# A change to a kernel

A Trainium2 kernel in Tile for eight cores. Each change is traced through the code before it is run; then its result is given, and at the end why.

## The inputs

From the reference program:

~~~python
D_MODEL = 1024
BATCH = 1
SEQ = 256
DEPTH = 2
D_FF = 2816
D_MIX = D_MODEL
POOL_CH = D_MIX // 2
POOL_WINDOWS = (2, 4, 8, 16)
POOL_GROUPS = len(POOL_WINDOWS)
POOL_GC = POOL_CH // POOL_GROUPS
CONV_CH = D_MIX - POOL_CH
CONV_WIDTH = 31
AB_IN = POOL_CH + 2 * CONV_CH
SGU_CH = D_MIX
SGU_HEADS = 8
SGU_HC = SGU_CH // SGU_HEADS
CHUNK = 128
N_EVEN = (DEPTH + 1) // 2
N_ODD = DEPTH // 2
EPS = 1e-6
kernel_name = "hybrid_pool_conv_sgu_macaron"
_drawn_inputs = setup_float32
def setup_float32(seed: int = 0) -> dict:
    key = jax.random.key(0)
    ks = iter(jax.random.split(key, 32))
    def nrm(shape, scale):
        return jax.random.normal(next(ks), shape, jnp.float32) * scale
    def gain(shape):
        return 1.0 + nrm(shape, 0.05)
    return {
        "x": nrm((BATCH, SEQ, D_MODEL), 1.0),
        "ffn1_norm": gain((DEPTH, D_MODEL)),
        "ffn1_w_in": nrm((DEPTH, D_MODEL, 2 * D_FF), D_MODEL ** -0.5),
        "ffn1_w_out": nrm((DEPTH, D_FF, D_MODEL), D_FF ** -0.5),
        "mix_norm": gain((DEPTH, D_MODEL)),
        "ffn2_norm": gain((DEPTH, D_MODEL)),
        "ffn2_w_in": nrm((DEPTH, D_MODEL, 2 * D_FF), D_MODEL ** -0.5),
        "ffn2_w_out": nrm((DEPTH, D_FF, D_MODEL), D_FF ** -0.5),
        "ab_w_in": nrm((N_EVEN, D_MODEL, AB_IN), D_MODEL ** -0.5),
        "pool_w": nrm((N_EVEN, POOL_GROUPS, POOL_GC, POOL_GC), POOL_GC ** -0.5),
        "pool_b": nrm((N_EVEN, POOL_GROUPS, POOL_GC), 0.02),
        "pool_scale": 0.5 + nrm((N_EVEN, POOL_CH), 0.05),
        "conv_w": nrm((N_EVEN, CONV_WIDTH, CONV_CH), CONV_WIDTH ** -0.5),
        "conv_b": nrm((N_EVEN, CONV_CH), 0.02),
        "conv_ln_g": gain((N_EVEN, CONV_CH)),
        "conv_ln_b": nrm((N_EVEN, CONV_CH), 0.02),
        "ab_w_out": nrm((N_EVEN, D_MIX, D_MODEL), D_MIX ** -0.5),
        "sgu_w_in": nrm((N_ODD, D_MODEL, 2 * SGU_CH), D_MODEL ** -0.5),
        "sgu_ln_g": gain((N_ODD, SGU_CH)),
        "sgu_ln_b": nrm((N_ODD, SGU_CH), 0.02),
        "sgu_w": nrm((N_ODD, SGU_HEADS, CHUNK, CHUNK), CHUNK ** -0.5),
        "sgu_b": 1.0 + nrm((N_ODD, SGU_HEADS, CHUNK), 0.05),
        "sgu_w_out": nrm((N_ODD, SGU_CH, D_MODEL), SGU_CH ** -0.5),
        "final_norm": gain((D_MODEL,)),
    }
def setup_float32(seed=0):
    import zlib
    import numpy as np
    out = dict(_drawn_inputs(seed))
    spreads = {}
    factors = {'pool_b': 7.805,
     'conv_b': 3.172,
     'conv_ln_b': 6.462,
     'sgu_ln_g': 3.727,
     'sgu_ln_b': 8.0,
     'sgu_b': 3.485}
    for name, (base, spread) in spreads.items():
        noise = np.random.default_rng([zlib.crc32(name.encode()), seed]).standard_normal(out[name].shape)
        drawn = base * np.exp(spread * noise) if base else spread * noise
        out[name] = __import__('jax').numpy.asarray(drawn.astype(out[name].dtype))
    for name, factor in factors.items():
        out[name] = (out[name] * factor).astype(out[name].dtype)
    return out
def setup_inputs():
    return {k: jnp.asarray(v).astype(jnp.bfloat16) for k, v in setup_float32(0).items()}
~~~

## The kernel

This version passes the check below. Parts that the changes do not touch are left out, as marked.

~~~python
import ml_dtypes
import numpy as np
import concourse.bass as bass
from concourse import mybir
EIGHT = ("core_a", "core_b", "hbm")
BF = mybir.dt.bfloat16
F32 = mybir.dt.float32
AF = mybir.ActivationFunctionType
OP = mybir.AluOpType
D, FF, FS = 1024, 2816, 352
MT = [128, 128, 96]
EPS = 1e-6
WINDOWS = (2, 4, 8, 16)
def input_shard_spec():
    return {
# ... lines 16 to 19 left out
        "sgu_ln_g": (None, EIGHT),
        "sgu_ln_b": (None, EIGHT),
        "sgu_b": (None, EIGHT, None),
        "conv_w": (None, None, EIGHT),
        "conv_b": (None, EIGHT),
        "conv_ln_g": (None, EIGHT),
        "conv_ln_b": (None, EIGHT),
        "pool_w": (None, ("core_a", "core_b"), "hbm", None),
        "pool_b": (None, ("core_a", "core_b"), None),
        "pool_scale": (None, ("core_a", "core_b")),
    }
def band_matrices():
    t = np.arange(128)
    out = np.zeros((4, 128, 3, 128), np.float32)
    for g, w in enumerate(WINDOWS):
        for tt in range(128):
            lo = max(0, tt - w + 1)
            out[g, lo : tt + 1, 0, tt] = 1.0 / min(tt + 1, w)
            out[g, lo : tt + 1, 1, tt] = 1.0 / w
            for s in range(tt - w + 1, 0):
                out[g, 128 + s, 2, tt] = 1.0 / w
# ... lines 41 to 43 left out
def kernel(tc, ins, outs):
# ... lines 45 to 49 left out
    sel_np = np.tile(np.eye(16, dtype=np.float32), (8, 1))
    st2_np = np.tile(np.eye(64, dtype=np.float32), (2, 1)) * 0.5
    const_d = nc.inline_tensor(
        np.concatenate([np.eye(128, dtype=np.float32), sel_np, 0.5 * sel_np, st2_np], axis=1).astype(npbf),
        name="k_consts")
    band_d = nc.inline_tensor(band_matrices().astype(npbf), name="k_bands")
# ... lines 56 to 62 stand in the diff
            for l in range(6):
                for n in range(2):
                    recv_a2a[h, l, n] = P.tile([128, 512], BF, name=f"ra{h}{l}{n}")
                    recv_ag[h, l, n] = P.tile([128, 128, 4], BF, name=f"rg{h}{l}{n}")
                    shared += [recv_a2a[h, l, n][:], recv_ag[h, l, n][:]]
                recv_rt[h, l] = P.tile([128, 1], F32, name=f"rt{h}{l}")
                shared.append(recv_rt[h, l][:])
            for m in range(2):
                recv_st[h, m] = P.tile([128, 8, 6], F32, name=f"rs{h}{m}")
                shared.append(recv_st[h, m][:])
        n_cc = 2 * (6 * 5 + 2)
        xt = [P.tile([128, D], BF, name=f"xt{h}") for h in range(2)]
# ... lines 75 to 80 left out
        prm0 = P.tile([40, 128], BF, name="prm0")
        prm1 = P.tile([32, 128], BF, name="prm1")
        band = P.tile([128, 3, 128], BF, name="band")
        win, wout = {}, {}
        for l in (0, 2, 3, 5):
            win[l] = P.tile([128, 8, 2, FS], BF, name=f"win{l}")
            wout[l] = P.tile([128, 3, D], BF, name=f"wout{l}")
        wab = P.tile([128, 8, 192], BF, name="wab")
        wabo_p = P.tile([128, D], BF, name="wabo_p")
        wabo_c = P.tile([64, D], BF, name="wabo_c")
        poolw = P.tile([64, 128], BF, name="poolw")
        wsg = P.tile([128, 8, 2, 128], BF, name="wsg")
# ... lines 93 to 96 left out
        convb_row = P.tile([1, 64], BF, name="convb_row")
        ones_col = P.tile([128, 1], BF, name="ones_col")
        ones_row = P.tile([1, 128], BF, name="ones_row")
        warm = P.tile([128, 512], BF, name="warm")
        mhalf = P.tile([128, 1], F32, name="mhalf")
        gvA = P.tile([128, 16], F32, name="gvA")
        gvec = P.tile([128, 40], F32, name="gvec")
        gv1 = P.tile([128, 32], F32, name="gv1")
        pbh = P.tile([128, 1], F32, name="pbh")
        gbuf = P.tile([128, 288], BF, name="gbuf")
        cdiag = P.tile([128, 16, 64], BF, name="cdiag")
        wT = P.tile([128, 128], BF, name="wT")
        tsg = P.tile([128, 128], F32, name="tsg")
        junk = P.tile([128, 1], F32, name="junk")
        SP = nc.sync
        ACT = nc.scalar
        def ffn_src(l):
            i, nm = {0: (0, "ffn1"), 2: (0, "ffn2"), 3: (1, "ffn1"), 5: (1, "ffn2")}[l]
            return ins[nm + "_w_in"][i], ins[nm + "_w_out"][i]
        def dma(o, i):
            return SP.dma_start(out=o, in_=i)
        def load_win(l, k):
            src = ffn_src(l)[0][k * 128:(k + 1) * 128, :].rearrange("p (g f) -> p g f", g=2)
            return dma(win[l][:, k, :, :], src[:, :, bass.ds(pid * FS, FS)])
        def load_wout(l, j):
            m = MT[j]
            return dma(wout[l][:m, j, :], ffn_src(l)[1][j * 128:j * 128 + m, :])
        def load_wab(lo, sec):
            src = ins["ab_w_in"][0].rearrange("(k p) f -> p k f", p=128)
            return dma(wab[:, :, lo:lo + 64], src[:, :, bass.ds(pid * 64 + sec, 64)])
        def loads_for(l):
            th = []
            if l == 4:
                src = ins["sgu_w_in"][0].rearrange("(k p) (g f) -> p k g f", p=128, g=2)
                for k in range(8):
                    th.append(lambda k=k: dma(wsg[:, k, :, :], src[:, k, :, bass.ds(pid * 128, 128)]))
                th.append(lambda: dma(wsgo[:], ins["sgu_w_out"][0]))
                th.append(lambda: dma(sgw[:], ins["sgu_w"][0, 0]))
                th.append(lambda: dma(sgb_row[:], ins["sgu_b"][0]))
                th.append(lambda: dma(sgbb[:], ins["sgu_ln_b"][0, :].partition_broadcast(128)))
            else:
                for k in range(8):
                    th.append(lambda k=k: load_win(l, k))
                for j in range(3):
# ... lines 141 to 159 stand in the diff
                return gvA[:, o:o + 8]
            o = {1: 0, 2: 16, 4: 8, 5: 24, 6: 32}[l]
            return gvec[:, o:o + 8]
        with tc.manual_schedule(engines={E.PE, E.DVE, E.Activation, E.Pool, E.SP}), \
                tc.collective(replica_groups=groups, shared_outs=shared, sems=n_cc) as cc:
            sem_i = [0]
# ... lines 166 to 168 left out
            def a2a(dst, src):
                s = next_sem()
                inc = cc.remote_dma_broadcast_einops(
                    dst[:], src[:], remote_sem=s, rearrange="R (S p) f -> S (R p) f")
# ... lines 173 to 176 left out
                cc.wait_inc(s, inc, acquire=[dst[:]])
            def rsqrt(src, m, tagn):
                r = W.tile([m, 1], F32, name="rs" + tagn, tag="rs" + tagn, bufs=4)
                nc.gpsimd.tensor_tensor(r[:], src, mhalf[:m, :], OP.pow)
                return r
# ... lines 182 to 189 stand in the diff
            nc.vector.memset(mhalf[:], -0.5)
            nc.vector.memset(ones_col[:], 1.0 / 1024.0)
            nc.vector.memset(ones_row[:], 1.0)
            nc.vector.memset(prm1[:], 0.0)
            nc.vector.memset(gbuf[:], 0.0)
            nc.vector.memset(junk[:], 0.0)
            ACT.activation(junk[:], mhalf[:], AF.Silu)
            for k in range(8):
                load_win(0, k)
            dma(xt[1][:], ins["x"][0, 128:256, :])
            for j in range(3):
# ... lines 201 to 224 stand in the diff
                    nc.tensor.matmul(pw[:, :cols], warm[:, 0:128], warm[:, :cols], start=True, stop=True)
            def prm_setupA():
                pt = psum("u", [128, 16], BF)
                nc.tensor.transpose(pt[:], prmA[:, :], ident[0:16, 0:16])
                nc.vector.tensor_copy(gvA[:], pt[:])
            def prm_setup0():
                pt = psum("u", [128, 40], BF)
                nc.tensor.transpose(pt[:], prm0[:, :], ident[0:40, 0:40])
                nc.vector.tensor_copy(gvec[:], pt[:])
            def prm_setup1():
                pt = psum("u", [128, 32], BF)
                nc.tensor.transpose(pt[:], prm1[:, :], ident[0:32, 0:32])
                nc.vector.tensor_copy(gv1[:], pt[:])
                nc.vector.tensor_scalar(pbh[:], gv1[:, 0:1], 0.5, None, OP.mult)
                nc.vector.tensor_tensor(
                    cdiag[:], st2.unsqueeze(1).to_broadcast([128, 16, 64]),
                    gv1[:, 16:32].unsqueeze(2).to_broadcast([128, 16, 64]), OP.mult)
            def start(h):
                ss = W.tile([128, 1], F32, name="ss")
                sq = W.tile([128, D], BF, name="sqs", bufs=1)
                ACT.activation(sq[:], xt[h][:], AF.Square, accum_out=ss[:])
                pts = []
                for n, tag in ((0, "sel"), (1, "o1")):
                    xn[h, 0, n] = P.tile([128, 128, 4], BF, name=f"xn0{h}{n}")
                    pt = psum(tag, [128, 4, 128], BF)
                    pts.append(pt)
                    for b in range(4):
                        nc.tensor.transpose(pt[:, b, :], xt[h][:, (4 * n + b) * 128:(4 * n + b + 1) * 128], ident)
                nc.vector.tensor_tensor(
                    xn[h, 0, 0][:].rearrange("p t k -> p k t"), pts[0][:],
                    G(0)[:, 0:4].unsqueeze(2).to_broadcast([128, 4, 128]), OP.mult)
                nc.vector.tensor_tensor(
                    xn[h, 0, 1][:].rearrange("p t k -> p k t"), pts[1][:],
                    G(0)[:, 4:8].unsqueeze(2).to_broadcast([128, 4, 128]), OP.mult)
                ms = W.tile([128, 1], F32, name="ms1")
                nc.vector.tensor_scalar(ms[:], ss[:], 1.0 / D, EPS, OP.mult, OP.add)
                rtok[h, 0] = rsqrt(ms[:], 128, "1")
            def start_own():
                pt = psum("sel", [128, 8, 32], BF)
# ... lines 264 to 268 left out
            def out_steps(h, l, parts):
                po = {}
                def mm(j, last):
                    lhs, rhs = parts(j)
                    for n in range(2):
                        if j == 0:
                            po[n] = psum(f"o{n}", [128, 512])
                        m_ = nc.tensor.matmul(po[n][:], lhs, rhs[:, n * 512:(n + 1) * 512],
                                              start=j == 0, stop=last)
                        if last:
                            sb = W.tile([128, 512], BF, name=f"part{h}{n}")
                            if n == 0:
                                ACT.copy(sb[:], po[n][:])
# ... lines 282 to 288 stand in the diff
                sl = sel[1.0 if l in (1, 4) else 0.5]
                def p1(n):
                    if n == 0:
                        st["xnew"] = P.tile([128, 8, 16], F32, name=f"xr{h}{l}")
                        st["sq"] = W.tile([128, 8, 16], BF, name="sq")
                    xnew = st["xnew"]
                    ks = slice(4 * n, 4 * n + 4)
                    pss = psum("sel", [128, 4, 16])
                    for b in range(4):
                        nc.tensor.matmul(pss[:, b, :], recv_a2a[h, l, n][:, b * 128:(b + 1) * 128],
                                         sl, start=True, stop=True)
                    nc.vector.tensor_tensor(xnew[:, ks, :], xres[h][:, ks, :], pss[:], OP.add)
                    xs = P.tile([128, 16, 4], BF, name=f"xsend{h}{l}{n}")
                    nc.vector.tensor_tensor(xs[:].rearrange("p t k -> p k t"), xnew[:, ks, :],
                                            G(l + 1)[:, ks].unsqueeze(2).to_broadcast([128, 4, 16]), OP.mult)
                    allgather(recv_ag[h, l, n], xs, "R p t k -> S p (R t) k")
                    xn[h, l + 1, n] = recv_ag[h, l, n]
                    if n == 1:
                        xres[h] = xnew
                        ACT.activation(st["sq"][:], xnew[:], AF.Square)
                def p2():
                    pst = psum("u", [16, 1])
                    for b in range(8):
                        nc.tensor.matmul(pst[:], st["sq"][:, b, :], ones_col[:], start=b == 0, stop=b == 7)
                    ms = W.tile([16, 1], F32, name="ms")
                    nc.vector.tensor_scalar(ms[:], pst[:], EPS, None, OP.add)
# ... lines 315 to 333 stand in the diff
                def tr(c):
                    m = MT[c]
                    pt, s = st[c]
                    hh = W.tile([128, 128], BF, name="hh", bufs=3)
                    nc.vector.scalar_tensor_tensor(hh[:, :m], pt[:, 1, :], rtok[h, l][:], s[:, :m], OP.mult, OP.mult)
                    pT = psum("u", [m, 128], BF)
                    nc.tensor.transpose(pT[:], hh[:, :m], ident)
                    if c == 1:
                        ACT.copy(ht[:m, c, :], pT[:])
                    else:
# ... lines 344 to 350 stand in the diff
                                             start=k == 0, stop=k == 7)
# ... lines 352 to 372 stand in the diff
                st = {}
# ... lines 374 to 383 stand in the diff
                    th = W.tile([128, 64], F32, name="th")
                    ACT.activation(th[:], pt[:, 64:128], AF.Tanh, scale=rh[:])
                    ar = W.tile([128, 64], F32, name="ar")
                    nc.vector.tensor_scalar(ar[:], pt[:, 0:64], r[:], None, OP.mult)
                    utok[h] = P.tile([128, 64], BF, name=f"utok{h}")
                    ACT.activation(utok[h][:], pt[:, 128:192], AF.Copy, scale=r[:])
                    gt = W.tile([128, 2, 64], BF, name="gt")
                    nc.vector.scalar_tensor_tensor(
                        gt[:], th[:].unsqueeze(1).to_broadcast([128, 2, 64]), 1.0,
                        ar[:].unsqueeze(1).to_broadcast([128, 2, 64]), OP.add, OP.mult)
                    st["gt"] = gt
                def tr():
                    pT = psum("u", [128, 128], BF)
                    nc.tensor.transpose(pT[:], st["gt"][:].rearrange("p a b -> p (a b)"), ident)
                    nc.vector.tensor_copy(gbuf[0:64, cols], pT[0:64, :])
                    ACT.copy(gbuf[64:128, colu], pT[64:128, :])
                def pool():
                    pp = psum("u", [64, 128])
                    if h == 0:
                        mm = nc.tensor.matmul(pp[:], utok[0][:], band[:, 0, :], start=True, stop=True)
# ... lines 404 to 425 stand in the diff
                    nc.tensor.matmul(pm[:], poolw[:], st["pl"][:], start=True, stop=True)
                    mp = W.tile([128, 128], BF, name="mp")
                    nc.vector.tensor_scalar(mp[:], pm[:], pbh[:], gv1[:, 1:2], OP.add, OP.mult)
                    st["mp"] = mp
                def ln():
                    mv = W.tile([128, 2], F32, name="mv")
                    nc.vector.bn_aggr(mv[:], recv_st[h, 0][:].rearrange("p r s -> p (r s)"))
                    ve = W.tile([128, 1], F32, name="ve")
                    nc.vector.tensor_scalar(ve[:], mv[:, 1:2], EPS, None, OP.add)
                    r = rsqrt(ve[:], 128, "v")
                    st["ln"] = (mv, r)
                def ln2():
                    mv, r = st["ln"]
                    yn = W.tile([128, 64], BF, name="yn")
                    nc.vector.tensor_scalar(yn[:], st["y"][:], mv[:, 0:1], r[:], OP.subtract, OP.mult)
                    pt = psum("u", [64, 128], BF)
                    nc.tensor.transpose(pt[:], yn[:], ident)
                    mc = W.tile([64, 128], BF, name="mc")
# ... lines 444 to 453 stand in the diff
                pt = psum("u", [128, 128], BF)
                nc.tensor.transpose(pt[:], msk[:], ident)
                nc.vector.tensor_copy(wT[:], pt[:])
                p2_ = psum("u", [128, 128])
                nc.tensor.matmul(p2_[:], sgbb[:], wT[:], start=True, stop=False)
                nc.tensor.matmul(p2_[:], ones_row[:], sgb_row[:], start=False, stop=True)
                nc.vector.tensor_copy(tsg[:], p2_[:])
            def sgu_front(h):
# ... lines 462 to 471 stand in the diff
                    nc.vector.bn_stats(bst[:], v[:])
                    allgather(recv_st[h, 1], bst, "R p s -> S p R s")
                    u = W.tile([128, 128], BF, name="usg")
                    ACT.activation(u[:], pt[:, 0, :], AF.Gelu, scale=rtok[h, l][:])
                    if h == 1:
                        ACT.activation(junk[:], mhalf[:], AF.Silu)
                    st["v"], st["u"] = v, u
                def tu():
                    pT = psum("u", [128, 128], BF)
                    nc.tensor.transpose(pT[:], st["u"][:], ident)
                    uT = W.tile([128, 128], BF, name="uT")
                    nc.vector.tensor_copy(uT[:], pT[:])
                    st["uT"] = uT
                def ln():
                    mv = W.tile([128, 2], F32, name="mv")
                    nc.vector.bn_aggr(mv[:], recv_st[h, 1][:].rearrange("p r s -> p (r s)"))
                    ve = W.tile([128, 1], F32, name="ve")
                    nc.vector.tensor_scalar(ve[:], mv[:, 1:2], EPS, None, OP.add)
                    st["ln"] = (mv, rsqrt(ve[:], 128, "v"))
                def mixm():
# ... lines 492 to 508 stand in the diff
                def one(n):
                    pt = psum(f"o{n}", [128, 4, 128], BF)
                    for b in range(4):
                        nc.tensor.transpose(pt[:, b, :], xk(h, 6, 4 * n + b), ident)
                    flat = pt[:].rearrange("p a b -> p (a b)")
                    cs = slice(512 * n, 512 * n + 512)
                    if n == 0:
                        nc.vector.tensor_scalar(osb[:, cs], flat, rtok[h, 6][:], None, OP.mult)
# ... lines 517 to 523 stand in the diff
                    if l == 1:
                        f = ab_front(h)
                    elif l == 4:
                        f = sgu_front(h)
                    else:
# ... lines 529 to 573 stand in the diff
~~~

## The check

Each version is built for the chip and then run in the instruction-level simulator with its race detector on. The run must end, and the outputs must be finite and agree with the reference within bounds. A version can fail by a data race, a semaphore race, a deadlock, NaN or inf, wrong values, a read of memory that it has not written, or a refusal by the build. The simulator fills memory that was never written with NaN and refuses most reads of bytes that still belong to an earlier tile. Tile gives a tile its slot at its first write; tiles of one tag take their slots in the order in which the code first writes them, while other ready work may be reordered; a deadlock over slots is found when the kernel is built.

## Change 1, to the kernel above

~~~diff
--- before.py
+++ after.py
@@ -56,7 +56,7 @@
     with tc.sbuf_pool(name="sb", bufs=1) as P, tc.sbuf_pool(name="wk", bufs=2) as W, \
             tc.psum_pool(name="ps", bufs=1) as PP:
         def psum(tag, shape, dt=F32):
-            return PP.tile(shape, dt, tag=tag, name="ps_" + tag, bufs=2 if tag in "gu" else 1)
+            return PP.tile(shape, dt, tag=tag, name="ps_" + tag, bufs=2 if tag == "u" else 1)
         recv_a2a, recv_ag, recv_st, recv_rt = {}, {}, {}, {}
         shared = []
         for h in range(2):
@@ -141,19 +141,9 @@
                     th.append(lambda j=j: load_wout(l, j))
             return th
         queue = loads_for(2) + loads_for(3) + loads_for(4) + loads_for(5)
-        def pump(after, n=1):
-            last_mm.append(after)
-            for _ in range(n):
-                if queue:
-                    d = queue.pop(0)()
-                    tc.add_manual_dep(
-                        d.ins, after.ins.name,
-                        mybir.DependencyInfo(mybir.DependencyClass.Sync, mybir.DependencyReason.DATA),
-                        reason="pace")
-        last_mm = []
-        def need(l):
-            while len(queue) > {0: 99, 1: 99, 2: 34, 3: 23, 4: 11, 5: 0}[l]:
-                pump(last_mm[-1])
+        def op(eng):
+            return lambda d, o, *deps: (eng, d, o, deps)
+        PE, DVE, AC, PO, DMA = (op(e) for e in ("PE", "DVE", "ACT", "PO", "DMA"))
         def G(l):
             if l in (0, 3):
                 o = {0: 0, 3: 8}[l]
@@ -182,8 +172,8 @@
             xn, xres, rtok = {}, {}, {}
             def xk(h, l, k):
                 return xn[h, l, k // 4][:, :, k % 4]
-            dma(xt[0][:], ins["x"][0, 0:128, :])
             pid = SP.partition_id()
+            ACT.dma_start(out=xt[0][:], in_=ins["x"][0, 0:128, :])
             ACT.dma_start(out=prmA[:], in_=ins["ffn1_norm"][:, :].rearrange("l (k p) -> (l k) p", p=128))
             ACT.dma_start(out=consts[:], in_=const_d[:, :])
             nc.vector.memset(warm[:], 0.0)
@@ -201,24 +191,31 @@
                 load_wout(0, j)
             for h in range(2):
                 dma(xown[h * 16:(h + 1) * 16, :], ins["x"][0, bass.ds(pid * 16 + h * 128, 16), :])
-            for r, nm in ((0, "mix_norm"), (16, "ffn2_norm")):
-                dma(prm0[r:r + 16, :], ins[nm][:, :].rearrange("l (k p) -> (l k) p", p=128))
-            dma(prm0[32:40, :], ins["final_norm"][:].rearrange("(k p) -> k p", p=128))
-            load_wab(0, 512)
-            load_wab(64, 1024)
-            load_wab(128, 0)
-            dma(prm1[0:1, :], ins["pool_b"][0])
-            dma(prm1[1:2, :], ins["pool_scale"][:, :])
-            dma(prm1[2:3, 0:64], ins["conv_ln_g"][:, :])
-            dma(prm1[3:4, 0:64], ins["conv_ln_b"][:, :])
-            dma(prm1[4:5, :], ins["sgu_ln_g"][:, :])
-            dma(prm1[16:31, :], ins["conv_w"][0, 0:30, :].rearrange("(j s) c -> j (s c)", s=2))
-            dma(prm1[31:32, 0:64], ins["conv_w"][0, 30:31, :])
-            dma(convb_row[:], ins["conv_b"][:, :])
-            dma(band[:], band_d[bass.ds((pid // 2) * 128, 128), :].rearrange("p (m t) -> p m t", m=3))
-            dma(poolw[:], ins["pool_w"][0, 0])
-            dma(wabo_p[:], ins["ab_w_out"][0, bass.ds((pid // 2) * 128, 128), :])
-            dma(wabo_c[:], ins["ab_w_out"][0, bass.ds(pid * 64 + 512, 64), :])
+            small = [
+                (prm0[0:16, :], ins["mix_norm"][:, :].rearrange("l (k p) -> (l k) p", p=128)),
+                (prm0[16:32, :], ins["ffn2_norm"][:, :].rearrange("l (k p) -> (l k) p", p=128)),
+                (prm0[32:40, :], ins["final_norm"][:].rearrange("(k p) -> k p", p=128)),
+                None, None, None,
+                (prm1[0:1, :], ins["pool_b"][0]),
+                (prm1[1:2, :], ins["pool_scale"][:, :]),
+                (prm1[2:3, 0:64], ins["conv_ln_g"][:, :]),
+                (prm1[3:4, 0:64], ins["conv_ln_b"][:, :]),
+                (prm1[4:5, :], ins["sgu_ln_g"][:, :]),
+                (prm1[16:31, :], ins["conv_w"][0, 0:30, :].rearrange("(j s) c -> j (s c)", s=2)),
+                (prm1[31:32, 0:64], ins["conv_w"][0, 30:31, :]),
+                (convb_row[:], ins["conv_b"][:, :]),
+                (band[:], band_d[bass.ds((pid // 2) * 128, 128), :].rearrange("p (m t) -> p m t", m=3)),
+                (poolw[:], ins["pool_w"][0, 0]),
+                (wabo_p[:], ins["ab_w_out"][0, bass.ds((pid // 2) * 128, 128), :]),
+                (wabo_c[:], ins["ab_w_out"][0, bass.ds(pid * 64 + 512, 64), :])]
+            secs = [(0, 512), (64, 1024), (128, 0)]
+            for it in small:
+                if it is None:
+                    load_wab(*secs.pop(0))
+                else:
+                    dma(*it)
+            for th in queue:
+                th()
             def dummies(n, cols=512):
                 pw = psum("dm", [128, 512])
                 for _ in range(n):
@@ -282,7 +279,6 @@
                             else:
                                 nc.vector.tensor_copy(sb[:], po[n][:])
                             a2a(recv_a2a[h, l, n], sb)
-                    pump(m_)
                 return mm
             def back(h, l):
                 st = {}
@@ -315,19 +311,23 @@
                     r = rsqrt(ms[:], 16, "16")
                     allgather(recv_rt[h, l], r, "R p o -> S (R p) o")
                     rtok[h, l + 1] = recv_rt[h, l]
-                return [("P1a", lambda: p1(0), 0.1, "Oy", 1.9), ("P1b", lambda: p1(1), 0.1, "Oy", 2.2),
-                        ("P2", p2, 0.2, "P1b", 0.65)]
+                return [("P1a", lambda: p1(0), [PE(.09, "S0", "A0"), DVE(.42, "xs0", "S0"), DMA(.36, "X0", "xs0")]),
+                        ("P1b", lambda: p1(1), [PE(.09, "S1", "A1"), DVE(.42, "xs1", "S1"), DMA(.36, "X1", "xs1"),
+                                                AC(.2, "sq", "xs1")]),
+                        ("P2", p2, [PE(.21, "pst", "sq"), DVE(.07, "ms", "pst"), PO(.51, "pw", "ms"),
+                                    DMA(.01, "R", "pw")])]
             def ffn_front(h, l):
                 ht = W.tile([128, 3, 128], BF, name=f"ht{h}")
                 st = {}
                 def proj(c, pt=None):
                     m = MT[c]
                     if pt is None:
-                        pt = psum("g", [128, 2, m])
+                        if c == 0:
+                            st["g"] = psum(f"g{h}", [128, 512])
+                        pt = st["g"][:, (c % 2) * 256:(c % 2) * 256 + 2 * m].rearrange("p (g m) -> p g m", g=2)
                         for k in range(8):
-                            mm = nc.tensor.matmul(pt[:], xk(h, l, k), win[l][:, k, :, c * 128:c * 128 + m],
+                            mm = nc.tensor.matmul(pt, xk(h, l, k), win[l][:, k, :, c * 128:c * 128 + m],
                                                   start=k == 0, stop=k == 7)
-                        pump(mm)
                     s = W.tile([128, 128], BF, name="silu", bufs=4)
                     ACT.activation(s[:, :m], pt[:, 0, :], AF.Silu, scale=rtok[h, l][:])
                     st[c] = (pt, s)
@@ -344,7 +344,7 @@
                         nc.vector.tensor_copy(ht[:m, c, :], pT[:])
                 o = out_steps(h, l, lambda j: (ht[:MT[j], j, :], wout[l][:MT[j], j, :]))
                 def first():
-                    pts = [psum(t, [128, 2, MT[c]]) for c, t in enumerate(("g", "g", "o0"))]
+                    pts = [psum(t, [128, 2, MT[c]]) for c, t in enumerate(("g0", "g1", "o0"))]
                     for k in range(8):
                         for c in range(3):
                             nc.tensor.matmul(pts[c][:], xk(h, l, k), win[l][:, k, :, c * 128:c * 128 + MT[c]],
@@ -352,21 +352,25 @@
                     for c in range(3):
                         proj(c, pts[c])
                 if (h, l) == (0, 0):
-                    c0 = [("C2", first, 3.0, None, 0)]
-                    c1 = []
-                    c2 = []
-                else:
-                    c0 = [("C0", lambda: proj(0), 1.05, "P1b", 2.0)]
-                    c1 = [("C1", lambda: proj(1), 1.05, "C0", 0)]
-                    c2 = [("C2", lambda: proj(2), 0.8, "C1", 0)]
-                t0 = "C0" if c1 else "C2"
-                t1 = "C1" if c1 else "C2"
-                return (c0 + c1 + [("T0", lambda: tr(0), 0.07, t0, 0.85)] + c2
-                        + [("T1", lambda: tr(1), 0.07, t1, 0.85),
-                           ("O0", lambda: o(0, False), 0.53, "T0", 0.4),
-                           ("T2", lambda: tr(2), 0.07, "C2", 0.75),
-                           ("O1", lambda: o(1, False), 0.53, "T1", 0.4),
-                           ("Oy", lambda: o(2, True), 0.53, "T2", 0.4)])
+                    front = [("CF", first, [PE(3.0, "c2")])]
+                    return front + [(f"T{c}", lambda c=c: tr(c), []) for c in range(3)] + [
+                        ("O0", lambda: o(0, False), []), ("O1", lambda: o(1, False), []),
+                        ("Oy", lambda: o(2, True), [AC(.48, "p0"), DVE(.6, "p1"), DMA(.36, "A0", "p0"),
+                                                    DMA(.36, "A1", "p1")])]
+                fr = []
+                for c, d in enumerate((1.05, 1.05, .79)):
+                    fr.append((f"C{c}", lambda c=c: proj(c),
+                               [PE(d / 2, "ca", "X0"), PE(d / 2, f"c{c}", "X1"), AC(.25, f"s{c}", f"c{c}", "R")]))
+                tt = []
+                for c in range(3):
+                    cp = (AC if c == 1 else DVE)(.15, f"ht{c}", f"tp{c}")
+                    tt.append((f"T{c}", lambda c=c: tr(c),
+                               [DVE(.26, f"hh{c}", f"s{c}"), PE(.07, f"tp{c}", f"hh{c}"), cp]))
+                oo = [("O0", lambda: o(0, False), [PE(.53, "o0", "ht0")]),
+                      ("O1", lambda: o(1, False), [PE(.53, "o1", "ht1")]),
+                      ("Oy", lambda: o(2, True), [PE(.53, "oy", "ht2"), AC(.48, "p0", "oy"), DVE(.6, "p1", "oy"),
+                                                  DMA(.36, "A0", "p0"), DMA(.36, "A1", "p1")])]
+                return [fr[0], fr[1], tt[0], fr[2], tt[1], oo[0], tt[2], oo[1], oo[2]]
             utok = {}
             def ab_front(h):
                 l = 1
@@ -374,10 +378,10 @@
                 cols = slice(30 + h * 128, 158 + h * 128)
                 colu = slice(29 + h * 128, 157 + h * 128)
                 def proj():
-                    pt = psum("g", [128, 192])
+                    st["g"] = psum(f"g{h}", [128, 512])
+                    pt = st["g"][:, 0:192]
                     for k in range(8):
-                        mm = nc.tensor.matmul(pt[:], xk(h, l, k), wab[:, k, :], start=k == 0, stop=k == 7)
-                    pump(mm)
+                        mm = nc.tensor.matmul(pt, xk(h, l, k), wab[:, k, :], start=k == 0, stop=k == 7)
                     r = rtok[h, l]
                     rh = W.tile([128, 1], F32, name="rh")
                     nc.vector.tensor_scalar(rh[:], r[:], 0.5, None, OP.mult)
@@ -404,22 +408,20 @@
                     else:
                         nc.tensor.matmul(pp[:], utok[1][:], band[:, 1, :], start=True, stop=False)
                         mm = nc.tensor.matmul(pp[:], utok[0][:], band[:, 2, :], start=False, stop=True)
-                    pump(mm)
                     pl = W.tile([64, 128], BF, name="pl")
                     ACT.copy(pl[:], pp[:])
                     st["pl"] = pl
                 def conv():
-                    py = psum("g", [128, 64])
-                    nc.tensor.matmul(py[:], ones_row[:], convb_row[:], start=True, stop=False)
+                    py = st["g"][:, 256:320]
+                    nc.tensor.matmul(py, ones_row[:], convb_row[:], start=True, stop=False)
                     for j in range(16):
                         o = h * 128 + 2 * j
-                        mm = nc.tensor.matmul(py[:], gbuf[:, o:o + 128], cdiag[:, j, :], start=False, stop=j == 15)
-                    pump(mm)
+                        mm = nc.tensor.matmul(py, gbuf[:, o:o + 128], cdiag[:, j, :], start=False, stop=j == 15)
                     bst = P.tile([128, 6], F32, name=f"bst{h}0")
-                    nc.vector.bn_stats(bst[:], py[:])
+                    nc.vector.bn_stats(bst[:], py)
                     allgather(recv_st[h, 0], bst, "R p s -> S p R s")
                     ysb = W.tile([128, 64], F32, name="ysb")
-                    ACT.copy(ysb[:], py[:])
+                    ACT.copy(ysb[:], py)
                     st["y"] = ysb
                 def mix():
                     pm = psum("u", [128, 128])
@@ -444,10 +446,19 @@
                     ACT.activation(mc[:], pt[:], AF.Silu, bias=gv1[0:64, 3:4], scale=gv1[0:64, 2:3])
                     st["mc"] = mc
                 o = out_steps(h, l, lambda j: (st["mc"][:], wabo_c[:]) if j else (st["mp"][:], wabo_p[:]))
-                return [("C0", proj, 0.8, "P1b", 2.0), ("T", tr, 0.07, "C0", 1.0), ("pool", pool, 0.1, "C0", 0.8),
-                        ("conv", conv, 0.57, "T", 0.45), ("mix", mix, 0.07, "pool", 0.5),
-                        ("ln", ln, 0.0, "conv", 1.7), ("O0", lambda: o(0, False), 0.53, "mix", 0.6),
-                        ("ln2", ln2, 0.07, "ln", 1.2), ("Oy", lambda: o(1, True), 0.53, "ln2", 0.6)]
+                return [("C0", proj, [PE(.4, "ca", "X0"), PE(.4, "c0", "X1"), DVE(.07, "rh", "R"),
+                                      AC(.2, "th", "c0", "rh"), DVE(.19, "ar", "c0"), AC(.2, "ut", "c0"),
+                                      DVE(.2, "gt", "th", "ar")]),
+                        ("T", tr, [PE(.07, "tp", "gt"), DVE(.13, "g0", "tp"), AC(.16, "g1", "tp")]),
+                        ("conv", conv, [PE(.6, "cv", "g0", "g1"), DVE(.13, "bs", "cv"), DMA(.07, "B", "bs"),
+                                        AC(.1, "y", "cv")]),
+                        ("pool", pool, [PE(.1, "pp", "ut"), AC(.16, "pl", "pp")]),
+                        ("mix", mix, [PE(.07, "pm", "pl"), DVE(.32, "mp", "pm")]),
+                        ("O0", lambda: o(0, False), [PE(.53, "o0", "mp")]),
+                        ("ln", ln, [DVE(.12, "mv", "B"), DVE(.07, "ve", "mv"), PO(.51, "rv", "ve")]),
+                        ("ln2", ln2, [DVE(.22, "yn", "rv"), PE(.07, "yt", "yn"), AC(.34, "mc", "yt")]),
+                        ("Oy", lambda: o(1, True), [PE(.53, "oy", "mc"), AC(.48, "p0", "oy"), DVE(.6, "p1", "oy"),
+                                                    DMA(.36, "A0", "p0"), DMA(.36, "A1", "p1")])]
             def sgu_setup():
                 msk = W.tile([128, 128], BF, name="msk")
                 nc.gpsimd.affine_select(msk[:], sgw[:], [[-1, 128]], OP.is_ge, 0.0, base=0, channel_multiplier=1)
@@ -462,10 +473,10 @@
                 l = 4
                 st = {}
                 def proj():
-                    pt = psum("g", [128, 2, 128])
+                    st["g"] = psum(f"g{h}", [128, 512])
+                    pt = st["g"][:, 0:256].rearrange("p (g m) -> p g m", g=2)
                     for k in range(8):
-                        mm = nc.tensor.matmul(pt[:], xk(h, l, k), wsg[:, k, :, :], start=k == 0, stop=k == 7)
-                    pump(mm)
+                        mm = nc.tensor.matmul(pt, xk(h, l, k), wsg[:, k, :, :], start=k == 0, stop=k == 7)
                     v = W.tile([128, 128], F32, name="v")
                     ACT.activation(v[:], pt[:, 1, :], AF.Gelu, scale=rtok[h, l][:])
                     bst = P.tile([128, 6], F32, name=f"bst{h}1")
@@ -492,17 +503,22 @@
                     mv, r = st["ln"]
                     vn = W.tile([128, 128], BF, name="vn")
                     nc.vector.tensor_scalar(vn[:], st["v"][:], mv[:, 0:1], r[:], OP.subtract, OP.mult)
-                    pm = psum("g", [128, 128])
-                    mm = nc.tensor.matmul(pm[:], vn[:], wT[:], start=True, stop=True)
-                    pump(mm)
+                    pm = st["g"][:, 256:384]
+                    mm = nc.tensor.matmul(pm, vn[:], wT[:], start=True, stop=True)
                     z = W.tile([128, 128], F32, name="z")
-                    nc.vector.scalar_tensor_tensor(z[:], pm[:], gv1[:, 4:5], tsg[:], OP.mult, OP.add)
+                    nc.vector.scalar_tensor_tensor(z[:], pm, gv1[:, 4:5], tsg[:], OP.mult, OP.add)
                     zu = W.tile([128, 128], BF, name="zu")
                     nc.vector.tensor_tensor(zu[:], z[:], st["uT"][:], OP.mult)
                     st["zu"] = zu
                 o = out_steps(h, l, lambda j: (st["zu"][:], wsgo[:]))
-                return [("C0", proj, 1.05, "P1b", 2.0), ("tu", tu, 0.07, "C0", 0.9), ("ln", ln, 0.0, "C0", 2.3),
-                        ("mixm", mixm, 0.07, "ln", 1.2), ("Oy", lambda: o(0, True), 0.53, "mixm", 0.8)]
+                return [("C0", proj, [PE(.53, "ca", "X0"), PE(.53, "c0", "X1"), AC(.25, "v", "c0", "R"),
+                                      DVE(.2, "bs", "v"), DMA(.07, "B", "bs"), AC(.25 + 1.4 * h, "u", "c0")]),
+                        ("tu", tu, [PE(.07, "ut", "u"), DVE(.13, "uT", "ut")]),
+                        ("ln", ln, [DVE(.12, "mv", "B"), DVE(.07, "ve", "mv"), PO(.51, "rv", "ve")]),
+                        ("mixm", mixm, [DVE(.26, "vn", "rv"), PE(.07, "pm", "vn"), DVE(.26, "z", "pm"),
+                                        DVE(.2, "zu", "z", "uT")]),
+                        ("Oy", lambda: o(0, True), [PE(.53, "oy", "zu"), AC(.48, "p0", "oy"), DVE(.6, "p1", "oy"),
+                                                    DMA(.36, "A0", "p0"), DMA(.36, "A1", "p1")])]
             def final(h):
                 r = {}
                 osb = P.tile([128, D], BF, name=f"osb{h}")
@@ -517,7 +533,8 @@
                     else:
                         ACT.activation(osb[:, cs], flat, AF.Copy, scale=rtok[h, 6][:])
                     dma(out[0, h * 128:(h + 1) * 128, cs], osb[:, cs])
-                return [("F0", lambda: one(0), 0.27, "P1b", 2.0), ("F1", lambda: one(1), 0.27, "P1b", 2.1)]
+                return [("F0", lambda: one(0), [PE(.27, "f0", "X0"), DVE(.4, "q0", "f0", "R")]),
+                        ("F1", lambda: one(1), [PE(.27, "f1", "X1"), AC(.57, "q1", "f1", "R")])]
             def stream(h):
                 s = []
                 for l in range(6):
@@ -529,45 +546,69 @@
                         f = ffn_front(h, l)
                     b = back(h, l)
                     if (h, l) == (0, 0):
-                        b = [("own", start_own, 0.3, None, 0)] + b + [("prm1", prm_setup1, 0.1, None, 0)]
+                        b = [("own", start_own, [PE(.3, "own")])] + b + [
+                            ("prm1", prm_setup1, [PE(.07, "pr"), DVE(1.4, "pd", "pr")])]
+                    if (h, l) == (0, 3):
+                        f = f[:-1] + [("sg", sgu_setup, [PE(.07, "g1"), DVE(.13, "g2", "g1"), PE(.2, "g3", "g2"),
+                                                         DVE(.2, "g4", "g3")])] + f[-1:]
                     if (h, l) == (1, 3):
-                        f = f[:-1] + [("sg", sgu_setup, 0.3, None, 0)] + f[-1:]
-                        f.append(("tab", lambda: ACT.activation(junk[:], mhalf[:], AF.Gelu), 0.0, None, 0))
-                    for name, fn, d, dep, lat in f + b:
-                        s.append((name, l, fn, d, dep, lat))
-                for name, fn, d, dep, lat in final(h):
-                    s.append((name, 6, fn, d, dep, lat))
+                        f.append(("tab", lambda: ACT.activation(junk[:], mhalf[:], AF.Gelu), [AC(1.4, "tab")]))
+                    s += [(name, l, fn, ops) for name, fn, ops in f + b]
+                s += [(name, 6, fn, ops) for name, fn, ops in final(h)]
                 return s
-            def run(streams, t0):
-                pe = 0.0
-                pos = [0, 0]
-                done = [dict(), dict()]
-                while pos[0] < len(streams[0]) or pos[1] < len(streams[1]):
+            LAT = {("PE", "DVE"): .2, ("PE", "ACT"): .2, ("ACT", "DVE"): .12, ("ACT", "PE"): .12, ("DVE", "PE"): .16,
+                   ("DVE", "ACT"): .12, ("DVE", "DVE"): .13, ("DVE", "PO"): .16, ("PO", "DVE"): .1,
+                   ("DVE", "DMA"): .5, ("ACT", "DMA"): .5, ("PO", "DMA"): .7, ("DMA", "PE"): .7, ("DMA", "DVE"): .7,
+                   ("DMA", "ACT"): .35}
+            def simulate(ops, clock, done):
+                clock, done = dict(clock), dict(done)
+                pe = None
+                for eng, d, o, deps in ops:
+                    t = clock[eng]
+                    for x in deps:
+                        if x in done:
+                            te, et = done[x]
+                            t = max(t, te + LAT.get((et, eng), 0.0))
+                    if pe is None and (eng == "PE" or not any(x[0] == "PE" for x in ops)):
+                        pe = t
+                    clock[eng] = t + d
+                    done[o] = (t + d, eng)
+                return pe if pe is not None else 0.0, clock, done
+            def run(streams):
+                clock = dict(PE=0.0, DVE=0.0, ACT=0.0, PO=0.0, DMA=0.0)
+                pos = [0] * len(streams)
+                done = [dict() for _ in streams]
+                owner = None
+                while True:
                     cand = []
-                    for h in range(2):
-                        if pos[h] == len(streams[h]):
-                            continue
-                        name, l, fn, d, dep, lat = streams[h][pos[h]]
-                        ready = t0[h]
-                        if dep is not None and dep in done[h]:
-                            ready = max(ready, done[h][dep] + lat)
-                        cand.append((max(ready, pe), ready, l, h))
-                    start_t, ready, l, h = min(cand)
-                    name, l, fn, d, dep, lat = streams[h][pos[h]]
-                    gap = start_t - pe
-                    if gap > 0.5 and 0 < l < 6:
-                        dummies(int((gap - 0.2) / 0.27))
-                    if name in ("C0", "sg"):
-                        need(l + 1 if name == "sg" else l)
+                    for h, q in enumerate(streams):
+                        if pos[h] < len(q):
+                            name, l, fn, ops = q[pos[h]]
+                            if name[0] in "OF" and owner not in (None, h):
+                                continue
+                            pe, c, dn = simulate(ops, clock, done[h])
+                            bias = .3 if name[0] == "P" else 0.0
+                            cand.append((max(pe - bias, clock["PE"]), l, h, pe, c, dn))
+                    if not cand:
+                        return
+                    _, l, h, pe, c, dn = min(cand, key=lambda x: x[:3])
+                    name, l, fn, ops = streams[h][pos[h]]
+                    gap = pe - clock["PE"]
+                    if gap > .35 and l < 6 and any(x[0] == "PE" for x in ops):
+                        dummies(int((gap - .2) / .066), 128)
                     fn()
+                    if name[0] == "O":
+                        owner = None if name == "Oy" else h
                     pos[h] += 1
-                    pe = start_t + d
-                    done[h][name] = pe
-            dummies(9)
+                    clock, done[h] = c, dn
+            dummies(6)
             prm_setupA()
             start(0)
             f0 = stream(0)
-            f0.pop(0)[2]()
+            for _ in range(4):
+                f0.pop(0)[2]()
             start(1)
+            for _ in range(3):
+                f0.pop(0)[2]()
             prm_setup0()
-            run([f0, stream(1)], [0.0, 1.0])
+            run([f0, stream(1)])
~~~

### Trace

1. Hunks in order.
 - `psum`: tag "u" keeps 2 bufs and every other tag gets 1.
 - `pump`, `last_mm`, `need` go; `op` and the builders `PE, DVE, AC, PO, DMA` come.
 - xt[0] moves to the ACT queue.
 - The small loads become a list, and all of `queue` is issued up front on SP.
 - Step tuples become (name, fn, ops).
 - `ffn_front`, `ab_front` and `sgu_front` use one [128,512] PSUM tile per stream, tags g0/g1, cut into column ranges.
 - `conv` moves before `pool`; `sg` moves to stream 0, layer 3.
 - `run` becomes a simulation with an `owner` for o0/o1; the prologue pops 4, then 3.

2. Bank count. The old tags were g×2, u×2, sel, o0, o1, dm = 8 banks. The new ones are g0, g1, u×2, sel, o0, o1, dm = 8. A [128,512] fp32 tile is 2 KiB, one bank. The total is exactly the eight that the PSUM page of the Trainium skill gives. In `tag == "u"` no other tag matches. It fits.

3. The shared g tile in an ffn layer. C0 writes columns 0:256, C1 256:512, and C2 (`c % 2` = 0, m = 96) 0:192. List order is C0, C1, T0, C2, T1, O0, T2, O1, Oy. Does C1's `start=k == 0` destroy C0's sums? All 8 of C0's matmuls precede C1 on PE. The Trainium skill (PSUM) says that `first_mm` clears the bits of the whole bank but not the data, and that cleared bytes stay readable. T0's `pt[:, 1, :]` read after C1 therefore still gets C0's numbers. The same holds for T1's read after C2.

4. Does C2 overwrite columns 0:192 before they are consumed? The readers are silu(0), emitted in C0, and hh0, emitted in T0; both come before C2 and touch the same tile, so C2 waits on them. C1's writes beside ACT's silu(0) read share bank and tile; two engines on one bank of a tensor are serialized by the framework, so no collision. Is there a cycle? C1 waits for silu(0), which waits for rtok; P2, which sends it, stands before C0 in the stream. Every edge points backward in emission.

5. `ab_front`: proj uses 0:192, conv 256:320 of the same tile. Proj's readers (th, ar, utok) are emitted inside C0, before conv. Conv's group opens with the ones_row matmul, `start=True`, then 16 matmuls with stop at j = 15, and nothing else opens in that bank meanwhile. `bn_stats(bst[:], py)` and the ACT copy follow. In `sgu_front`, proj uses 0:256 and mixm 256:384 with a single matmul; v and u are read in C0. The tile lives until ln2's predecessor conv, or until mixm; the next layer's C0 of the same stream comes later. No other stream uses that tag.

6. The exception is `first`, in which stream 0 takes g0, g1 and o0. Popped before stream 1 runs: CF, T0, T1, T2 (4 pops, index 2 is fn). T1 ends the g1 tile and T2 ends o0. Then `start(1)` takes sel and o1, both read on DVE inside it; then O0, O1, Oy take o0 and o1. The list (0,0) has CF, three T, O0, O1, Oy = 7 = 4 + 3. Three silu tiles are live at most, of 4.

7. o0/o1 between streams. `owner` is set by a name beginning with "O" other than Oy and cleared by Oy; "own" is lowercase and unaffected. The owner's stream always offers its own next step, so `cand` cannot become empty before Oy. F0 and F1 are held while the other stream owns the banks, and each ends its tile within the step. sgu has only Oy, which opens and closes the pair at once.

8. Slots of shared work tags. silu: each ffn stream has C0 and C1 live, and T0 comes before C2, so 2 per stream, 4 of 4. hh is local to its step. gt (C0→T), pl, mp (mix→O0), ysb (conv→ln2), mv, v, uT, zu: one per stream, 2 bufs. u tiles are written and read within one step. The `sq` tile lives from P1b to P2. No chain needs a third slot.

9. Does the new `run` emit stream-1 readers before stream-0 writers? `prm1` writes gv1 and cdiag. First trip: own and C0 of stream 1 both have pe 0.0 and l 0, so h = 0 wins. Then P1a (0.3 − 0.3 = 0) and P1b go; PE stands at 0.48. P2 waits on sq, pe 1.87, biased 1.57; so C0 (0.48) and C1 (1.53) of stream 1 go. P2 follows at 2.58 − 0.3, and prm1 wins the tie with T0 by h. It precedes all layer 1.

10. `pool` of h = 1 reads `utok[0]`, and conv of h = 1 reads gbuf columns from 128, written by stream 0's T. Stream 0's layer-1 C0 becomes ready near 2.6 and its T near 6. Stream 1 then still has C2, T1, O0, T2, O1, Oy, then the exchange and P1, P2 before its C0. The writers come first.

11. `sg` now stands before stream 0's Oy in layer 3, so wT and tsg precede stream 0's mixm in layer 4, and stream 1 would have to overtake by about a layer to get ahead. "sg" uses u tiles only, so holding o0/o1 open across it is harmless.

12. Loads. Without pacing, each weight tile is a distinct name in a one-buffer pool, written once; no load overwrites live bytes, and readers depend on their loads. `pid` is bound before any thunk runs. small: prm0 rows 0:16, 16:32, 32:40 match G's offsets 0, 8, 16, 24, 32; the three `None` entries consume three `secs`. prm1's memset stands before its DMAs. ACT's load of xt[0] is a plain HWDGE copy.

13. Names and counts. `pump` and `need` have no caller left in the printed lines. The collectives are still 12×5 + 4 = 64 = `n_cc`, each with its own call of next_sem, in an order fixed by constants and hence equal on all cores. Lines 166–168 and 173–176 are left out, so the waiting engine is not visible; emission remains a valid order. Dummies: gap above .35 gives at least 2 matmuls into dm, never read.

14. Weighing: the riskiest access is C2's reuse of columns 0:192 and hh reads after a later `start` in that bank; the list order `fr[0], fr[1], tt[0], fr[2]` with same-tile dependencies closes it. The next is stream order on `utok[0]` and gbuf, closed by the simulated times. No fault was found; the forecast is a pass, with some doubt over unseen lines.

Verdict before the run: it passes the check (chance of passing: 86 in 100).

### Result

The version passed the check.

## Why change 1 passed

A near version deadlocked:

~~~text
concourse.bass_interp.DeadlockException: Deadlock detected!
Tile ps_g_503 (needed by I-504, InstMatmult from kernel.py::381) is waiting for a slot of tag 'g' of pool 'ps' (bufs=2); all of that tag's slots are held by ps_g_466, ps_g_477.
If the tiles on a line above must be live at the same time, raise bufs= for their tag or give some of them another tag.
Core 0, ins I-505, InstMatmult from kernel.py::381 deadlocked waiting for instruction I-504, InstMatmult from kernel.py::381 to start in instruction I-505
Core 0, ins I-506, InstMatmult from kernel.py::381 deadlocked waiting for instruction I-505, InstMatmult from kernel.py::381 to start in instruction I-506
[cut]
~~~

From that version to this one (the hunks that bear on the fault; one other is left out):

~~~diff
--- before.py
+++ after.py
@@ -57,5 +57,5 @@
             tc.psum_pool(name="ps", bufs=1) as PP:
         def psum(tag, shape, dt=F32):
-            return PP.tile(shape, dt, tag=tag, name="ps_" + tag, bufs=2 if tag in "gu" else 1)
+            return PP.tile(shape, dt, tag=tag, name="ps_" + tag, bufs=2 if tag == "u" else 1)
         recv_a2a, recv_ag, recv_st, recv_rt = {}, {}, {}, {}
         shared = []
@@ -323,7 +323,9 @@
                     m = MT[c]
                     if pt is None:
-                        pt = psum("g", [128, 2, m])
+                        if c == 0:
+                            st["g"] = psum(f"g{h}", [128, 512])
+                        pt = st["g"][:, (c % 2) * 256:(c % 2) * 256 + 2 * m].rearrange("p (g m) -> p g m", g=2)
                         for k in range(8):
-                            mm = nc.tensor.matmul(pt[:], xk(h, l, k), win[l][:, k, :, c * 128:c * 128 + m],
+                            mm = nc.tensor.matmul(pt, xk(h, l, k), win[l][:, k, :, c * 128:c * 128 + m],
                                                   start=k == 0, stop=k == 7)
                     s = W.tile([128, 128], BF, name="silu", bufs=4)
@@ -343,5 +345,5 @@
                 o = out_steps(h, l, lambda j: (ht[:MT[j], j, :], wout[l][:MT[j], j, :]))
                 def first():
-                    pts = [psum(t, [128, 2, MT[c]]) for c, t in enumerate(("g", "g", "o0"))]
+                    pts = [psum(t, [128, 2, MT[c]]) for c, t in enumerate(("g0", "g1", "o0"))]
                     for k in range(8):
                         for c in range(3):
@@ -377,7 +379,8 @@
                 colu = slice(29 + h * 128, 157 + h * 128)
                 def proj():
-                    pt = psum("g", [128, 192])
+                    st["g"] = psum(f"g{h}", [128, 512])
+                    pt = st["g"][:, 0:192]
                     for k in range(8):
-                        mm = nc.tensor.matmul(pt[:], xk(h, l, k), wab[:, k, :], start=k == 0, stop=k == 7)
+                        mm = nc.tensor.matmul(pt, xk(h, l, k), wab[:, k, :], start=k == 0, stop=k == 7)
                     r = rtok[h, l]
                     rh = W.tile([128, 1], F32, name="rh")
@@ -410,14 +413,14 @@
                     st["pl"] = pl
                 def conv():
-                    py = psum("g", [128, 64])
-                    nc.tensor.matmul(py[:], ones_row[:], convb_row[:], start=True, stop=False)
+                    py = st["g"][:, 256:320]
+                    nc.tensor.matmul(py, ones_row[:], convb_row[:], start=True, stop=False)
                     for j in range(16):
                         o = h * 128 + 2 * j
-                        mm = nc.tensor.matmul(py[:], gbuf[:, o:o + 128], cdiag[:, j, :], start=False, stop=j == 15)
+                        mm = nc.tensor.matmul(py, gbuf[:, o:o + 128], cdiag[:, j, :], start=False, stop=j == 15)
                     bst = P.tile([128, 6], F32, name=f"bst{h}0")
-                    nc.vector.bn_stats(bst[:], py[:])
+                    nc.vector.bn_stats(bst[:], py)
                     allgather(recv_st[h, 0], bst, "R p s -> S p R s")
                     ysb = W.tile([128, 64], F32, name="ysb")
-                    ACT.copy(ysb[:], py[:])
+                    ACT.copy(ysb[:], py)
                     st["y"] = ysb
                 def mix():
@@ -471,7 +474,8 @@
                 st = {}
                 def proj():
-                    pt = psum("g", [128, 2, 128])
+                    st["g"] = psum(f"g{h}", [128, 512])
+                    pt = st["g"][:, 0:256].rearrange("p (g m) -> p g m", g=2)
                     for k in range(8):
-                        mm = nc.tensor.matmul(pt[:], xk(h, l, k), wsg[:, k, :, :], start=k == 0, stop=k == 7)
+                        mm = nc.tensor.matmul(pt, xk(h, l, k), wsg[:, k, :, :], start=k == 0, stop=k == 7)
                     v = W.tile([128, 128], F32, name="v")
                     ACT.activation(v[:], pt[:, 1, :], AF.Gelu, scale=rtok[h, l][:])
@@ -500,8 +504,8 @@
                     vn = W.tile([128, 128], BF, name="vn")
                     nc.vector.tensor_scalar(vn[:], st["v"][:], mv[:, 0:1], r[:], OP.subtract, OP.mult)
-                    pm = psum("g", [128, 128])
-                    mm = nc.tensor.matmul(pm[:], vn[:], wT[:], start=True, stop=True)
+                    pm = st["g"][:, 256:384]
+                    mm = nc.tensor.matmul(pm, vn[:], wT[:], start=True, stop=True)
                     z = W.tile([128, 128], F32, name="z")
-                    nc.vector.scalar_tensor_tensor(z[:], pm[:], gv1[:, 4:5], tsg[:], OP.mult, OP.add)
+                    nc.vector.scalar_tensor_tensor(z[:], pm, gv1[:, 4:5], tsg[:], OP.mult, OP.add)
                     zu = W.tile([128, 128], BF, name="zu")
                     nc.vector.tensor_tensor(zu[:], z[:], st["uT"][:], OP.mult)
@@ -575,4 +579,5 @@
                 pos = [0] * len(streams)
                 done = [dict() for _ in streams]
+                owner = None
                 while True:
                     cand = []
@@ -580,4 +585,6 @@
                         if pos[h] < len(q):
                             name, l, fn, ops = q[pos[h]]
+                            if name[0] in "OF" and owner not in (None, h):
+                                continue
                             pe, c, dn = simulate(ops, clock, done[h])
                             bias = .3 if name[0] == "P" else 0.0
@@ -591,4 +598,6 @@
                         dummies(int((gap - .2) / .066), 128)
                     fn()
+                    if name[0] == "O":
+                        owner = None if name == "Oy" else h
                     pos[h] += 1
                     clock, done[h] = c, dn
~~~

The easiest break was slot order between the two streams. The near version shared tag 'g' with two slots. Its message shows ab_front's projection (I-504) waiting while `ps_g_466` and `ps_g_477` hold both; I-505 and I-506 queue behind it.

The message does not name the holders' steps. Likely they are stream 1's layer-0 C0 and C1. By the model in `run` as printed for this version, stream 0's layer-1 C0 starts at 2.86, before stream 1's T0, which would end the first tile. T0's `hh` then stands on the Vector engine behind ab_front's `ar`, which needs the blocked matmul.

This version still emits in that order, but `st["g"] = psum(f"g{h}", [128, 512])` gives each stream its own bank. Stream 0 waits only for g0, whose earlier user, `first`, was finished by T0 before `run`. C0, C1 and C2 are column ranges of one tile, so C1 needs no second slot; conv and mixm reuse it likewise.

The rule is inferred from the message, Tile's stated slot order and the emission order: when all of a tag's slots are held, none of those tiles ever frees if the releasing read of each is queued behind work that needs the waiting tile. The starting kernel also shared 'g' with two slots; likely its old `run` order protected it.

The `owner` test does the same for o0 and o1. No run printed here isolates it.

On a chip. No chip run of this version is shown, and a pass in the simulator leaves that open.

The trace in hindsight. Steps 3 to 7 decided it: per-stream tiles, backward edges, `first` finished beforehand, and `owner` for o0/o1. The trace never named the shared-tag cycle; step 14 ranked column reuse as riskiest.

Step 9: "(0.3 − 0.3 = 0)" is false: `max(pe - bias, clock["PE"])` gives 0.3. "P2 follows at 2.58 − 0.3" is false: the key is 2.58. "prm1 wins the tie with T0 by h" is false: prm1 is at 2.79, T0 at 3.48, because P2 moved the DVE clock to 3.06.

Step 10: "still has C2, T1, O0, T2, O1, Oy" omits T0, which is also pending.

The step 13 conclusion on collectives rested on left-out lines; step 11's overtaking bound was an estimate. The pass settles both for this simulated run.

To carry over. When an emission order across two streams is recomputed, check for each shared PSUM tag whether one stream can ask for a slot while the other holds all of them with its releasing reads still unemitted. Per-stream tags, or an owner for tiles held across steps, close it.
